# A change to a kernel

A Trainium2 kernel in Tile for eight cores. Each change is traced through the code before it is run; then its result is given, and at the end why.

## The inputs

From the reference program:

~~~python
D_MODEL = 1024
BATCH = 1
SEQ = 256
DEPTH = 2
HEAD_DIM = 64
N_MIXERS = 4
N_HEADS = D_MODEL // (N_MIXERS * HEAD_DIM)
W_A = N_HEADS * HEAD_DIM
W_B = N_HEADS * HEAD_DIM
W_C = N_HEADS * HEAD_DIM
W_D = N_HEADS * HEAD_DIM
D_MIX = W_A + W_B + W_C + W_D
IN_COLS = 3 * W_A + 2 * W_B + 3 * W_C + 3 * W_D
MOBA_BLOCK = 256
MOBA_TOPK = 3
MOBA_Q_CHUNK = 32
SGU_CHUNK = 128
CONV_WIDTH = 3
DILATED_PATTERNS = ((128, 1), (512, 4), (2048, 16))
D_FF = 2816
N_EXPERTS = 8
TOP_K = 2
MOE_BLOCK = 256
N_DENSE = (DEPTH + 1) // 2
N_MOE = DEPTH // 2
RMS_EPS = 1e-6
LN_EPS = 1e-5
ATTN_SCALE = HEAD_DIM ** -0.5
kernel_name = 'hybrid_moba_sgu_conv_dilated_moe_block'
_drawn_inputs = setup_float32
def setup_float32(seed: int = 0) -> dict:
    key = jax.random.key(0)
    ks = jax.random.split(key, 18)
    def nrm(k, shape, scale):
        return jax.random.normal(k, shape, jnp.float32) * scale
    return {
        'x': nrm(ks[0], (BATCH, SEQ, D_MODEL), 1.0),
        'g_mix': 1.0 + nrm(ks[1], (DEPTH, D_MODEL), 0.02),
        'w_in': nrm(ks[2], (DEPTH, D_MODEL, IN_COLS), D_MODEL ** -0.5),
        'sgu_ln_g': 1.0 + nrm(ks[3], (DEPTH, W_B), 0.02),
        'sgu_w': nrm(ks[4], (DEPTH, N_HEADS, SGU_CHUNK, SGU_CHUNK), SGU_CHUNK ** -0.5),
        'sgu_b': nrm(ks[5], (DEPTH, N_HEADS, SGU_CHUNK), 0.02),
        'conv_w': nrm(ks[6], (DEPTH, CONV_WIDTH, W_C), CONV_WIDTH ** -0.5),
        'w_out': nrm(ks[7], (DEPTH, D_MIX, D_MODEL), D_MIX ** -0.5),
        'g_ffn': 1.0 + nrm(ks[8], (DEPTH, D_MODEL), 0.02),
        'dense_w_gate': nrm(ks[9], (N_DENSE, D_MODEL, D_FF), D_MODEL ** -0.5),
        'dense_w_up': nrm(ks[10], (N_DENSE, D_MODEL, D_FF), D_MODEL ** -0.5),
        'dense_w_down': nrm(ks[11], (N_DENSE, D_FF, D_MODEL), D_FF ** -0.5),
        'router_w': nrm(ks[12], (N_MOE, D_MODEL, N_EXPERTS), D_MODEL ** -0.5),
        'moe_w_gate': nrm(ks[13], (N_MOE, N_EXPERTS, D_MODEL, D_FF), D_MODEL ** -0.5),
        'moe_w_up': nrm(ks[14], (N_MOE, N_EXPERTS, D_MODEL, D_FF), D_MODEL ** -0.5),
        'moe_w_down': nrm(ks[15], (N_MOE, N_EXPERTS, D_FF, D_MODEL), D_FF ** -0.5),
        'g_final': 1.0 + nrm(ks[16], (D_MODEL,), 0.02),
    }
def setup_float32(seed=0):
    import zlib
    import numpy as np
    out = dict(_drawn_inputs(seed))
    spreads = {}
    factors = {'sgu_ln_g': 3.694, 'sgu_b': 3.52, 'g_final': 2.862}
    for name, (base, spread) in spreads.items():
        noise = np.random.default_rng([zlib.crc32(name.encode()), seed]).standard_normal(out[name].shape)
        drawn = base * np.exp(spread * noise) if base else spread * noise
        out[name] = __import__('jax').numpy.asarray(drawn.astype(out[name].dtype))
    for name, factor in factors.items():
        out[name] = (out[name] * factor).astype(out[name].dtype)
    return out
def setup_inputs():
    return {k: jnp.asarray(v).astype(jnp.bfloat16) for k, v in setup_float32(0).items()}
~~~

## The kernel

This version passes the check below.

~~~python
import numpy as np
import concourse.bass as bass
from concourse import mybir
BF = mybir.dt.bfloat16
F32 = mybir.dt.float32
I32 = mybir.dt.int32
ACTF = mybir.ActivationFunctionType
ALU = mybir.AluOpType
AX = mybir.AxisListType
ALL = ("core_a", "core_b", "hbm")
CAP = 88
NL = [1.6, 1.9, 4.5, 1.6, 1.6, 2.2, 5.5, 5.0, 3.3]
NEG = -1.0e30
GC1 = 0.044715 ** 0.5
def input_shard_spec():
    return {
        "conv_w": (None, None, ALL),
        "sgu_ln_g": (None, ALL),
        "w_out": (None, None, ALL),
        "dense_w_gate": (None, None, ALL),
        "dense_w_up": (None, None, ALL),
        "dense_w_down": (None, ALL, None),
        "moe_w_gate": (None, ALL, None, None),
        "moe_w_up": (None, ALL, None, None),
        "moe_w_down": (None, ALL, None, None),
    }
def _tables():
    i = np.arange(256)[:, None]
    j = np.arange(256)[None, :]
    d = i - j
    causal = d >= 0
    cnt_d = (causal & (d <= 128)).astype(int) + (causal & (d % 4 == 0)) + (causal & (d % 16 == 0))
    per_core = np.zeros((8, 128, 384 + 8), np.float32)
    for c in range(8):
        cnt = causal.astype(int) if c < 4 else cnt_d
        b = np.where(cnt > 0, np.log(np.maximum(cnt, 1)), NEG).astype(np.float32)
        per_core[c, :, 0:128] = b[0:128, 0:128]
        per_core[c, :, 128:384] = b[128:256, :]
        per_core[c, :, 384 + c] = 1.0
    return per_core
class InOrder:
    def __init__(self, tc, eng):
        self._tc, self._eng = tc, eng
    def __getattr__(self, name):
        f = getattr(self._eng, name)
        if not callable(f):
            return f
        def call(*a, **k):
            r = f(*a, **k)
            if hasattr(r, "ins"):
                self._tc.keep_in_program_order(r)
            return r
        return call
def kernel(tc, ins, outs):
    nc = tc.nc
    V, S, G, T, Y = (InOrder(tc, e) for e in (nc.vector, nc.scalar, nc.gpsimd, nc.tensor, nc.sync))
    GROUP = [list(range(8))]
    t_core = nc.inline_tensor(_tables(), name="tab_core")
    SYNC = mybir.DependencyInfo(mybir.DependencyClass.Sync, mybir.DependencyReason.DATA)
    def after(dma, inst):
        if inst is not None:
            tc.add_manual_dep(dma.ins, inst.ins.name, SYNC, reason="pace")
    with tc.sbuf_pool(name="sb", bufs=1) as sb, tc.psum_pool(name="ps", bufs=1) as ps, \
            tc.sbuf_pool(name="wk", bufs=1) as wk:
        x_tok = sb.tile([128, 2, 1024], BF, name="x_tok", tag="B")
        gr = sb.tile([16, 128], BF, name="gr")
        gr2 = sb.tile([16, 128], BF, name="gr2")
        wi = [sb.tile([128, 8, 352], BF, name=f"wi{l}", tag=f"m{5 + l}") for l in range(2)]
        core = sb.tile([128, 392], F32, name="core")
        bias = core[:, 0:384]
        emask = core[:, 384:392]
        wsg2 = sb.tile([128, 2, 128], BF, name="wsg2")
        bsr = sb.tile([1, 2, 128], BF, name="bsr")
        cw2 = sb.tile([32, 2, 3], BF, name="cw2")
        lngb = sb.tile([128, 2, 32], BF, name="lngb")
        wo_t = sb.tile([128, 2, 8, 128], BF, name="wo", tag="wo")
        wo = [wo_t[:, 0], wo_t[:, 1]]
        grow = sb.tile([1, 2, 128], BF, name="grow")
        rtr = sb.tile([128, 8], BF, name="rtr")
        wgu = sb.tile([128, 2, 8, 352], BF, name="wgu", tag="m1")
        wg, wu = wgu[:, 0], wgu[:, 1]
        wd = sb.tile([128, 3, 1024], BF, name="wd", tag="m2")
        mg = sb.tile([128, 8, 2816], BF, name="mg")
        mu = sb.tile([128, 8, 2816], BF, name="mu")
        onesb = sb.tile([128, 512], BF, name="onesb")
        onesf_t = sb.tile([128, 128], F32, name="onesf")
        onesf = onesf_t[:]
        ident = sb.tile([128, 128], BF, name="ident")
        identf_t = sb.tile([128, 128], F32, name="identf")
        identf = identf_t[:]
        tri = sb.tile([128, 128], BF, name="tri")
        triu_t = sb.tile([128, 128], F32, name="triu")
        triu = triu_t[:]
        negh = sb.tile([128, 2], F32, name="negh")
        iot = sb.tile([128, 256], F32, name="iot")
        gallf = sb.tile([128, 4, 8], F32, name="gallf")
        halfr = sb.tile([1, 32], BF, name="halfr")
        resid = sb.tile([128, 256], F32, name="resid0", tag="r0")
        gslf = sb.tile([128, 4], F32, name="gslf")
        rtrf = sb.tile([128, 8], F32, name="rtrf")
        dcw = sb.tile([32, 6, 32], BF, name="dcw")
        lngf = sb.tile([128, 2, 32], F32, name="lngf")
        wT = [sb.tile([128, 128], BF, name=f"wT{l}") for l in range(2)]
        scr = sb.tile([128, 4], F32, name="scr")
        def warm(n):
            pd = ps.tile([128, 512], F32, name="pd", tag="pd")
            for _ in range(n):
                T.matmul(pd[:], onesb[:, 0:128], onesb[:], start=True, stop=True)
        xr = ins["x"][0].rearrange("(t p) d -> p t d", p=128)
        Y.dma_start(out=x_tok[:, 0, :], in_=xr[:, 0, :])
        Y.dma_start(out=gr[0:16, :], in_=ins["g_mix"][:].rearrange("l (t p) -> (l t) p", p=128))
        Y.dma_start(out=x_tok[:, 1, :], in_=xr[:, 1, :])
        pid = Y.partition_id()
        tpid = T.partition_id()
        def wi_parts(l, E, p, names, put=None):
            put = put or (lambda us, o, i: E.dma_start(out=o, in_=i))
            w = ins["w_in"][l].rearrange("(t p) d -> p t d", p=128)
            hb = p * 64 + (p // 4) * 1792
            if "v" in names:
                for t in range(0, 8, 4):
                    put(0.22, wi[l][:, t:t + 4, 192:224], w[:, t:t + 4, bass.ds(p * 32 + 1024, 32)])
            if "a" in names:
                for n in (2, 0, 1):
                    put(0.73, wi[l][:, :, n * 64:(n + 1) * 64], w[:, :, bass.ds(hb + n * 256, 64)])
            if "u" in names:
                put(0.45, wi[l][:, :, 224:256], w[:, :, bass.ds(p * 32 + 768, 32)])
                for n in range(3):
                    put(0.45, wi[l][:, :, 256 + 32 * n:288 + 32 * n],
                        w[:, :, bass.ds(p * 32 + 1280 + 256 * n, 32)])
        def load_wo(l, put=lambda us, o, i: Y.dma_start(out=o, in_=i)):
            w = ins["w_out"][l]
            put(0.36, wo[l][0:64, 0:4, :], w[0:256].rearrange("(r p) c -> p r c", p=64))
            put(0.36, wo[l][0:64, 4:8, :], w[768:1024].rearrange("(r p) c -> p r c", p=64))
            put(0.36, wo[l][64:96, :, :], w[256:512].rearrange("(r p) c -> p r c", p=32))
            put(0.36, wo[l][96:128, :, :], w[512:768].rearrange("(r p) c -> p r c", p=32))
        wi_parts(0, Y, pid, "au")
        Y.dma_start(out=core[:], in_=t_core[bass.ds(pid, 1)].rearrange("o p f -> p (o f)"))
        load_wo(0)
        for w_, nm in ((wg, "dense_w_gate"), (wu, "dense_w_up")):
            for k in range(0, 8, 2):
                Y.dma_start(out=w_[:, k:k + 2, :], in_=ins[nm][0].rearrange("(t p) d -> p t d", p=128)[:, k:k + 2, :])
        mgs = ins["moe_w_gate"][0, 0].rearrange("(t p) f -> p t f", p=128)
        mus = ins["moe_w_up"][0, 0].rearrange("(t p) f -> p t f", p=128)
        mds = ins["moe_w_down"][0, 0].rearrange("(i p) c -> p i c", p=128)
        queue = []
        def later(us, out, in_):
            queue.append((us, out, in_))
        for j in range(3):
            m = 128 if j < 2 else 96
            later(0.8, wd[0:m, j, :], ins["dense_w_down"][0][j * 128:j * 128 + m, :])
        wi_parts(1, None, pid, "vau", later)
        load_wo(1, later)
        for a in range(0, 2816, 704):
            for k in range(8):
                for (o, i) in ((mg, mgs), (mu, mus)):
                    later(0.55, o[:, k, a:a + 704], i[:, k, a:a + 704])
        def pump(us, inst=None):
            first = True
            while queue and us > 0:
                t, o, i = queue.pop(0)
                us -= t
                d = Y.dma_start(out=o, in_=i)
                if first:
                    after(d, inst)
                first = False
        pump(NL[0])
        V.memset(onesb[:], 1.0)
        G.affine_select(out=ident[:], in_=onesb[:, 0:128], pattern=[[-1, 128]], compare_op=ALU.is_equal, fill=0.0, base=0, channel_multiplier=1)
        V.memset(onesf, 1.0)
        gpid = G.partition_id()
        wi_parts(0, G, gpid, "v")
        G.affine_select(out=identf_t[:], in_=onesf, pattern=[[-1, 128]], compare_op=ALU.is_equal, fill=0.0, base=0, channel_multiplier=1)
        G.memset(negh[:], -0.5)
        for l in range(2):
            G.dma_start(out=cw2[:, l, :], in_=ins["conv_w"][l].rearrange("k c -> c k"), allow_slow_non_contiguous=True)
        G.dma_start(out=lngb[:], in_=ins["sgu_ln_g"][:].unsqueeze(0).broadcast_to([128, 2, 32]))
        V.memset(scr[:], 0.0)
        V.memset(halfr[:], 0.5)
        S.activation(scr[:, 0:1], scr[:, 0:1], ACTF.Exp)
        warm(4)
        ss0 = wk.tile([128, 2], F32, name="ss0")
        junk = sb.tile([128, 1024], BF, name="junk", tag="A")
        junk2 = sb.tile([128, 1024], BF, name="junk2", tag="m0")
        pgr = ps.tile([128, 32], BF, name="pgr", tag="p2")
        xT0 = sb.tile([128, 8, 256], BF, name="xT0", tag="m3")
        px = [ps.tile([128, 4, 256], BF, name=f"px{q}", tag=f"p{q}") for q in range(2)]
        def xtrans(t):
            for k in range(8):
                T.transpose(px[k // 4][:, k % 4, t * 128:(t + 1) * 128], x_tok[:, t, k * 128:(k + 1) * 128], ident[:])
        S.activation(junk[:], x_tok[:, 0, :], ACTF.Square, scale=1.0 / 32.0, accum_out=ss0[:, 0:1])
        xtrans(0)
        T.transpose(pgr[:, 0:16], gr[0:16, :], ident[0:16, 0:16])
        xtrans(1)
        pxs = ps.tile([128, 256], BF, name="pxs", tag="p5")
        for t in range(2):
            T.transpose(pxs[:, t * 128:(t + 1) * 128], x_tok[:, t, bass.ds(tpid * 128, 128)], ident[:])
        warm(2)
        V.tensor_copy(gallf[:, 0:2].rearrange("p a b -> p (a b)"), pgr[:, 0:16])
        V.tensor_tensor_reduce(junk2[:], x_tok[:, 1, :], x_tok[:, 1, :], 1.0 / 1024.0, 0.0, ALU.mult, ALU.add, ss0[:, 1:2])
        rstd0 = wk.tile([128, 2], F32, name="rstd")
        V.tensor_scalar(rstd0[:], ss0[:], 1e-6, None, ALU.add)
        G.tensor_tensor(rstd0[:], rstd0[:], negh[:], ALU.pow)
        for k in range(8):
            if k % 4 < 2:
                S.activation(xT0[:, k, :], px[k // 4][:, k % 4, :], ACTF.Copy, scale=gallf[:, 0, k:k + 1])
            else:
                V.tensor_scalar(xT0[:, k, :], px[k // 4][:, k % 4, :], gallf[:, 0, k:k + 1], None, ALU.mult)
        S.copy(resid[:], pxs[:])
        G.dma_start(out=wsg2[:], in_=ins["sgu_w"][:, bass.ds(gpid // 2, 1)].rearrange("l o p f -> p (l o) f"))
        G.dma_start(out=gr2[:], in_=ins["g_ffn"][:].rearrange("l (t p) -> (l t) p", p=128))
        G.dma_start(out=bsr[:], in_=ins["sgu_b"][:, bass.ds(gpid // 2, 1), :].rearrange("l o f -> o l f"))
        G.affine_select(out=triu_t[:], in_=onesf, pattern=[[1, 128]], compare_op=ALU.is_ge, fill=0.0, base=0, channel_multiplier=-1)
        def late_loads():
            G.dma_start(out=grow[:, 0, :], in_=ins["g_ffn"][1:2, bass.ds(gpid * 128, 128)])
            G.dma_start(out=grow[:, 1, :], in_=ins["g_final"][bass.ds(gpid * 128, 128)].unsqueeze(0))
            G.dma_start(out=rtr[:], in_=ins["router_w"][0, bass.ds(gpid * 128, 128), :])
            G.affine_select(out=tri[:], in_=onesb[:, 0:128], pattern=[[1, 128]], compare_op=ALU.is_gt, fill=0.0, base=0, channel_multiplier=-1)
            G.iota(iot[:], [[1, 256]], base=0, channel_multiplier=0, allow_small_or_imprecise_dtypes=True)
        def consts_mixer():
            V.tensor_tensor(dcw[:], ident[0:32, 0:32].unsqueeze(1).broadcast_to([32, 6, 32]),
                            cw2[:].rearrange("p l k -> p (l k)").unsqueeze(2).broadcast_to([32, 6, 32]), ALU.mult)
            V.tensor_scalar(lngf[:], lngb[:], 0.25, None, ALU.mult)
        def consts_w():
            pt = ps.tile([128, 2, 128], BF, name="ptr", tag="prb")
            for l in range(2):
                T.transpose(pt[:, l, :], wsg2[:, l, :], ident[:])
            return pt
        def consts_resid():
            pg2 = ps.tile([128, 16], BF, name="pg2", tag="p5")
            T.transpose(pg2[:], gr2[:], ident[0:16, 0:16])
            V.tensor_copy(gallf[:, 2:4].rearrange("p a b -> p (a b)"), pg2[:])
            gm = wk.tile([128, 4, 8], F32, name="gm")
            G.tensor_tensor(gm[:], gallf[:], emask.unsqueeze(1).broadcast_to([128, 4, 8]), ALU.mult)
            V.tensor_reduce(gslf[:], gm[:], axis=AX.X, op=ALU.add)
        rst = [sb.tile([128, 8, 4], F32, name=f"rst{l}") for l in range(2)]
        ry = [sb.tile([128, 8, 256], BF, name="ry0", tag="A"), sb.tile([128, 8, 256], BF, name="ry1")]
        rx = [sb.tile([128, 8, 256], BF, name="rx0", tag="B"), sb.tile([128, 8, 256], BF, name="rx1")]
        rss = [sb.tile([128, 8, 2], F32, name=f"rss{n}") for n in range(2)]
        rpart = sb.tile([128, 8, 256], BF, name="rpart", tag="m0")
        rxt = sb.tile([128, 8, 2, 128], BF, name="rxt")
        rlg = sb.tile([128, 8, 18], F32, name="rlg")
        rfs = sb.tile([128, 8, 2], F32, name="rfs")
        rdm = sb.tile([128, 8, 4], F32, name="rdm")
        rfin = sb.tile([128, 8, 2, 128], BF, name="rfin")
        bufs = [rdm, rfin, *rst, *ry, *rx, *rss, rpart, rxt, rlg, rfs]
        NS = 2 + 2 + 2 + 2 + 1 + 2 + 3 + 2 + 1
        with tc.collective(replica_groups=GROUP, shared_outs=[b[:] for b in bufs], sems=NS) as cc:
            sems = list(cc.sems)
            def gather(dst, src):
                s = sems.pop(0)
                inc = cc.remote_dma_broadcast_einops(dst, src, remote_sem=s, repeat="R p f -> S p R f")
                cc.wait_inc(s, inc, acquire=[dst])
            def bcast(r):
                dg = wk.tile([128, 2, 128], F32, name="dg")
                pb = ps.tile([128, 256], F32, name="prb", tag="prb")
                for t in range(2):
                    V.tensor_scalar(dg[:, t, :], identf, r[:, t:t + 1], None, ALU.mult)
                    T.matmul(pb[:, t * 128:(t + 1) * 128], onesf, dg[:, t, :], start=True, stop=True)
                return pb
            def send_x(n, psum, resid_in, gcol, resid_out, rg, nload):
                xg = wk.tile([128, 256], BF, name="xg")
                i = V.scalar_tensor_tensor(xg[:], psum[:], gslf[:, gcol:gcol + 1], rg[:], ALU.mult, ALU.add)
                gather(rx[n][:], xg[:])
                V.tensor_tensor(resid_out[:], psum[:], resid_in[:], ALU.add)
                sq = wk.tile([128, 256], BF, name="sq")
                S.activation(sq[:], resid_out[:], ACTF.Square)
                warm(3)
                pss = ps.tile([128, 2], F32, name="pss", tag="p0")
                for t in range(2):
                    T.matmul(pss[:, t:t + 1], sq[:, t * 128:(t + 1) * 128], onesb[:, 0:1], start=True, stop=True)
                ss = wk.tile([128, 2], F32, name="ss")
                i = V.tensor_scalar(ss[:], pss[:], 1.0 / 1024.0, 0.125e-6, ALU.mult, ALU.add)
                gather(rss[n][:], ss[:])
                pump(nload, i)
            def scaled_resid(r, gcol):
                rg = wk.tile([128, 256], F32, name="rg", tag="rg")
                V.tensor_scalar(rg[:], r[:], gslf[:, gcol:gcol + 1], None, ALU.mult)
                return rg
            def recv_rstd(n):
                s = wk.tile([128, 2], F32, name="ssr")
                V.tensor_reduce(s[:], rss[n][:].rearrange("p R t -> p t R"), axis=AX.X, op=ALU.add)
                r = wk.tile([128, 2], F32, name="rstd")
                G.tensor_tensor(r[:], s[:], negh[:], ALU.pow)
                return r
            def z_matmuls(l, xT):
                W = wi[l]
                ptk = ps.tile([128, 2, 96], F32, name="ptk", tag="p2")
                for t in range(2):
                    for k in range(8):
                        T.matmul(ptk[:, t, :], xT[:, k, t * 128:(t + 1) * 128], W[:, k, 128:224], start=k == 0, stop=k == 7)
                pqk = ps.tile([128, 256], F32, name="pqk", tag="p3")
                for k in range(8):
                    T.matmul(pqk[:], W[:, k, 0:128], xT[:, k, :], start=k == 0, stop=k == 7)
                return ptk, pqk
            def z2_matmuls(l, xT):
                pz2 = ps.tile([128, 256], F32, name="pz2", tag="p4")
                for k in range(8):
                    T.matmul(pz2[:], wi[l][:, k, 224:352], xT[:, k, :], start=k == 0, stop=k == 7)
                return pz2
            def mixer(l, xT, ptk, pqk, rstd, nload, nmid):
                rb = bcast(rstd)
                pz2 = z2_matmuls(l, xT)
                zv = wk.tile([128, 2, 32], F32, name="zv")
                qv = wk.tile([128, 2, 32], F32, name="qv")
                vB = wk.tile([128, 2, 32], F32, name="vB")
                st = wk.tile([128, 4], F32, name="st")
                jk = wk.tile([128, 32], F32, name="jk")
                kT = wk.tile([64, 256], BF, name="kT")
                qT = wk.tile([64, 256], BF, name="qT")
                for t in range(2):
                    V.tensor_scalar(zv[:, t, :], ptk[:, t, 64:96], rstd[:, t:t + 1], None, ALU.mult)
                S.activation(qv[:], zv[:], ACTF.Square, scale=GC1)
                i = V.scalar_tensor_tensor(qv[:], qv[:], 1.0, zv[:], ALU.add, ALU.mult)
                S.activation(qv[:], qv[:], ACTF.Tanh, scale=0.7978845608028654)
                S.copy(rbs[:], rb[:])
                for t in range(2):
                    V.scalar_tensor_tensor(vB[:, t, :], qv[:, t, :], 1.0, zv[:, t, :], ALU.add, ALU.mult, accum_out=st[:, t:t + 1])
                for t in range(2):
                    V.tensor_tensor_reduce(jk[:], vB[:, t, :], vB[:, t, :], 1.0, 1024.0 * 0.125e-5, ALU.mult, ALU.add, st[:, 2 + t:3 + t])
                gather(rst[l][:], st[:])
                pump(nmid, i)
                V.tensor_tensor(kT[:], pqk[64:128, :], rbs[64:128, :], ALU.mult)
                V.scalar_tensor_tensor(qT[:], pqk[0:64, :], 0.125, rbs[0:64, :], ALU.mult, ALU.mult)
                psc = ps.tile([128, 384], F32, name="psc", tag="p5")
                T.matmul(psc[:, 0:128], qT[:, 0:128], kT[:, 0:128], start=True, stop=True)
                T.matmul(psc[:, 128:384], qT[:, 128:256], kT[:, :], start=True, stop=True)
                if l == 0:
                    warm(3)
                    ptw = consts_w()
                    warm(4)
                else:
                    warm(6)
                z2 = wk.tile([128, 256], F32, name="z2")
                V.tensor_tensor(z2[:], pz2[:], rbs[:], ALU.mult)
                uq = wk.tile([128, 256], F32, name="uq")
                S.activation(uq[0:32, :], z2[0:32, :], ACTF.Square, scale=GC1)
                sc = wk.tile([128, 384], F32, name="sc", tag="u4")
                nm = wk.tile([128, 2], F32, name="nm")
                pr = wk.tile([128, 384], BF, name="pr")
                zz = wk.tile([128, 2], F32, name="zz")
                dz = wk.tile([128, 2, 128], BF, name="dz")
                rz = wk.tile([128, 2], F32, name="rz")
                vA = wk.tile([128, 2, 64], BF, name="vA")
                for t, (a, b) in enumerate([(0, 128), (128, 384)]):
                    V.tensor_tensor_reduce(sc[:, a:b], psc[:, a:b], bias[:, a:b], -1.0, 3.0e38, ALU.add, ALU.min,
                                           nm[:, t:t + 1])
                    S.activation(pr[:, a:b], sc[:, a:b], ACTF.Exp, scale=-1.0, bias=nm[:, t:t + 1],
                                 accum_out=zz[:, t:t + 1])
                if l == 0:
                    consts_mixer()
                zc = wk.tile([32, 258], BF, name="zc")
                G.memset(zc[:, 0:2], 0.0)
                V.tensor_tensor(zc[:, 2:258], z2[64:96, :], z2[96:128, :], ALU.mult)
                V.scalar_tensor_tensor(uq[0:32, :], uq[0:32, :], 1.0, z2[0:32, :], ALU.add, ALU.mult)
                for t in range(2):
                    S.activation(vA[:, t, :], ptk[:, t, 0:64], ACTF.Copy, scale=rstd[:, t:t + 1])
                S.activation(uq[0:32, :], uq[0:32, :], ACTF.Tanh, scale=0.7978845608028654)
                sm = wk.tile([128, 4], F32, name="sm")
                V.tensor_reduce(sm[:], rst[l][:].rearrange("p R t -> p t R"), axis=AX.X, op=ALU.add)
                va = wk.tile([128, 2], F32, name="va")
                V.scalar_tensor_tensor(va[:], sm[:, 0:2], -1.0 / 262144.0, sm[:, 0:2], ALU.mult, ALU.mult)
                V.scalar_tensor_tensor(va[:], sm[:, 2:4], 1.0 / 1024.0, va[:], ALU.mult, ALU.add)
                rs = wk.tile([128, 2], F32, name="rs")
                G.tensor_tensor(rs[:], va[:], negh[:], ALU.pow)
                mean = wk.tile([128, 2], F32, name="mean")
                V.tensor_scalar(mean[:], sm[:, 0:2], 1.0 / 256.0, None, ALU.mult)
                V.reciprocal(rz[:], zz[:])
                for t in range(2):
                    V.tensor_scalar(dz[:, t, :], ident[:], rz[:, t:t + 1], None, ALU.mult)
                pyy = ps.tile([128, 256], F32, name="pyy", tag="p1")
                for k in range(3):
                    T.matmul(pyy[96:128, :], dcw[:, l * 3 + k, :], zc[:, k:k + 256], start=k == 0, stop=k == 2)
                warm(3)
                ppt = ps.tile([128, 384], F32, name="ppt", tag="p0")
                T.matmul(ppt[:, 0:128], pr[:, 0:128], dz[:, 0, :], start=True, stop=True)
                T.matmul(ppt[:, 128:256], pr[:, 128:256], dz[:, 1, :], start=True, stop=True)
                T.matmul(ppt[:, 256:384], pr[:, 256:384], dz[:, 1, :], start=True, stop=True)
                pT = wk.tile([128, 384], BF, name="pT")
                S.copy(pT[:], ppt[:])
                yT = wk.tile([128, 256], BF, name="yT")
                T.matmul(pyy[0:64, 0:128], vA[:, 0, :], pT[:, 0:128], start=True, stop=True)
                T.matmul(pyy[0:64, 128:256], vA[:, 0, :], pT[:, 128:256], start=True, stop=False)
                T.matmul(pyy[0:64, 128:256], vA[:, 1, :], pT[:, 256:384], start=False, stop=True)
                vn = wk.tile([128, 2, 32], BF, name="vn")
                for t in range(2):
                    V.scalar_tensor_tensor(vn[:, t, :], vB[:, t, :], mean[:, t:t + 1], lngf[:, l, :], ALU.subtract, ALU.mult)
                ws = wk.tile([128, 2, 128], BF, name="ws")
                if l == 0:
                    for n in range(2):
                        V.tensor_tensor(wT[n][:], ptw[:, n, :], triu, ALU.mult)
                V.tensor_scalar(ws[:, 0, :], wT[l][:], rs[:, 0:1], None, ALU.mult)
                S.activation(ws[:, 1, :], wT[l][:], ACTF.Copy, scale=rs[:, 1:2])
                gu = wk.tile([128, 256], F32, name="gu")
                V.scalar_tensor_tensor(gu[64:96, :], uq[0:32, :], 1.0, z2[0:32, :], ALU.add, ALU.mult)
                psv = ps.tile([128, 256], F32, name="psv", tag="p2")
                for t in range(2):
                    T.matmul(psv[64:96, t * 128:(t + 1) * 128], halfr[:], bsr[:, l, :], start=True, stop=False)
                    T.matmul(psv[64:96, t * 128:(t + 1) * 128], vn[:, t, :], ws[:, t, :], start=False, stop=True)
                S.copy(yT[0:64, :], pyy[0:64, :])
                V.tensor_tensor(yT[96:128, :], pyy[96:128, :], z2[32:64, :], ALU.mult)
                i = V.tensor_tensor(yT[64:96, :], psv[64:96, :], gu[64:96, :], ALU.mult)
                gather(ry[l][:], yT[:])
                pump(nload, i)
            rbs = sb.tile([128, 256], F32, name="rbs")
            z0 = z_matmuls(0, xT0)
            mixer(0, xT0, *z0, rstd0, NL[1], 0)
            consts_resid()
            late_loads()
            rg0 = scaled_resid(resid, 2)
            S.activation(scr[:, 1:2], scr[:, 1:2], ACTF.Silu)
            warm(7)
            px1 = ps.tile([128, 256], F32, name="px1", tag="p2")
            for R in range(8):
                T.matmul(px1[:], wo[0][:, R, :], ry[0][:, R, :], start=R == 0, stop=R == 7)
            resid1 = sb.tile([128, 256], F32, name="resid1", tag="r1")
            send_x(0, px1, resid, 2, resid1, rg0, NL[2])
            warm(2)
            def ffn_mm(j, p):
                m = 128 if j < 2 else 96
                pgu = ps.tile([128, 2, 256], F32, name="pgu", tag=p)
                for n, w in enumerate((wg, wu)):
                    for k in range(8):
                        T.matmul(pgu[0:m, n, :], w[:, k, j * 128:j * 128 + m], rx[0][:, k, :], start=k == 0, stop=k == 7)
                return pgu
            def ffn_act(j, pgu):
                m = 128 if j < 2 else 96
                gs = wk.tile([128, 2, 256], F32, name="gs", tag="u1")
                V.tensor_tensor(gs[0:m, 0, :], pgu[0:m, 0, :], rbs[0:m], ALU.mult)
                sl = wk.tile([128, 256], F32, name="sl", tag="u3", bufs=2)
                S.activation(sl[0:m], gs[0:m, 0, :], ACTF.Silu)
                V.tensor_tensor(gs[0:m, 1, :], pgu[0:m, 1, :], rbs[0:m], ALU.mult)
                at = wk.tile([128, 256], BF, name="at", bufs=2)
                i = V.tensor_tensor(at[0:m], sl[0:m], gs[0:m, 1, :], ALU.mult)
                return at, i
            def ffn_down(j, at):
                m = 128 if j < 2 else 96
                for c in range(8):
                    T.matmul(pac[c // 2][:, c % 2, :], wd[0:m, j, c * 128:(c + 1) * 128], at[0:m, :],
                             start=j == 0 and c % 2 == 0, stop=j == 2 and c % 2 == 1)
            rstd1 = recv_rstd(0)
            pg0 = ffn_mm(0, "p3")
            rb1 = bcast(rstd1)
            pg1 = ffn_mm(1, "p4")
            S.copy(rbs[:], rb1[:])
            pac = [ps.tile([128, 2, 256], F32, name=f"pac{n}", tag=("p0", "p1", "p2", "pd")[n]) for n in range(4)]
            a0, i = ffn_act(0, pg0)
            pump(NL[3], i)
            ffn_down(0, a0)
            pg2 = ffn_mm(2, "p5")
            a1, i = ffn_act(1, pg1)
            ffn_down(1, a1)
            a2, i = ffn_act(2, pg2)
            pump(NL[4], i)
            ffn_down(2, a2)
            fpart = sb.tile([128, 8, 256], BF, name="fpart", tag="A")
            S.activation(scr[:, 2:3], scr[:, 2:3], ACTF.Exp)
            for n in range(4):
                if n % 2:
                    i = V.tensor_copy(fpart[:, 2 * n:2 * n + 2, :], pac[n][:])
                else:
                    S.copy(fpart[:, 2 * n:2 * n + 2, :], pac[n][:])
            s_ = sems.pop(0)
            inc = cc.remote_dma_broadcast_einops(rpart[:], fpart[:], remote_sem=s_, rearrange="R p S f -> S p R f")
            cc.wait_inc(s_, inc, acquire=[rpart[:]])
            pump(NL[5], i)
            rg1 = scaled_resid(resid1, 1)
            gbf = sb.tile([128, 2, 128], F32, name="gbf")
            pgb = ps.tile([128, 256], F32, name="pgb", tag="p3")
            T.matmul(pgb[:], onesb[0:1, 0:128], grow[:].rearrange("o a b -> o (a b)"), start=True, stop=True)
            S.copy(gbf[:].rearrange("p a b -> p (a b)"), pgb[:])
            G.tensor_copy(rtrf[:], rtr[:])
            G.tensor_scalar(rtrf[:], rtrf[:], gslf[:, 3:4], None, ALU.mult)
            warm(6)
            px2 = ps.tile([128, 256], F32, name="px2", tag="p2")
            for R in range(8):
                T.matmul(px2[:], ident[:], rpart[:, R, :], start=R == 0, stop=R == 7)
            resid2 = sb.tile([128, 256], F32, name="resid2", tag="r0")
            send_x(1, px2, resid1, 1, resid2, rg1, NL[6])
            res2t = sb.tile([128, 2, 128], F32, name="res2t", tag="r2")
            prt = ps.tile([128, 256], F32, name="prt", tag="p1")
            for t in range(2):
                T.transpose(prt[:, t * 128:(t + 1) * 128], resid2[:, t * 128:(t + 1) * 128], identf)
            S.copy(res2t[:].rearrange("p t c -> p (t c)"), prt[:])
            warm(3)
            rstd2 = recv_rstd(1)
            z1 = z_matmuls(1, rx[1])
            mixer(1, rx[1], *z1, rstd2, NL[8], NL[7])
            warm(7)
            px3T = ps.tile([128, 256], F32, name="px3T", tag="p3")
            for R in range(8):
                T.matmul(px3T[:], wo[1][:, R, :], ry[1][:, R, :], start=R == 0, stop=R == 7)
            px3 = ps.tile([128, 2, 128], F32, name="px3", tag="p2")
            def px3_mm(t):
                for R in range(8):
                    T.matmul(px3[:, t, :], ry[1][:, R, t * 128:(t + 1) * 128], wo[1][:, R, :], start=R == 0, stop=R == 7)
            px3_mm(0)
            x3T = wk.tile([128, 256], F32, name="x3T", tag="rg")
            V.tensor_tensor(x3T[:], px3T[:], resid2[:], ALU.add)
            sq3 = wk.tile([128, 256], BF, name="sq")
            S.activation(sq3[:], x3T[:], ACTF.Square)
            plg = ps.tile([128, 18], F32, name="plg", tag="p0")
            for t in range(2):
                T.matmul(plg[:, t * 8:(t + 1) * 8], x3T[:, t * 128:(t + 1) * 128], rtrf[:], start=True, stop=True)
            for t in range(2):
                T.matmul(plg[:, 16 + t:17 + t], sq3[:, t * 128:(t + 1) * 128], onesb[:, 0:1], start=True, stop=True)
            px3_mm(1)
            lgs = wk.tile([128, 18], F32, name="lgs")
            V.tensor_copy(lgs[:, 0:16], plg[:, 0:16])
            i = V.tensor_scalar(lgs[:, 16:18], plg[:, 16:18], 1.0 / 1024.0, 0.125e-6, ALU.mult, ALU.add)
            gather(rlg[:], lgs[:])
            pump(1e9, i)
            x3 = sb.tile([128, 2, 128], F32, name="x3", tag="r1")
            V.tensor_tensor(x3[:], px3[:], res2t[:], ALU.add)
            xg3 = sb.tile([128, 2, 128], BF, name="xg3")
            i = V.tensor_tensor(xg3[:], x3[:], gbf[:, 0, :].unsqueeze(1).broadcast_to([128, 2, 128]), ALU.mult)
            gather(rxt[:].rearrange("p R t c -> p R (t c)"), xg3[:].rearrange("p t c -> p (t c)"))
            MD = [(0, 2, "m5"), (2, 4, "m3"), (4, 7, "m2"), (7, 12, "m1"), (12, 18, "m0"), (18, 20, "m6"), (20, 22, "A")]
            md = {}
            for (a, b, tg) in MD:
                t_ = sb.tile([128, b - a, 1024], BF, name=f"md{a}", tag=tg)
                for f in range(a, b):
                    md[f] = t_[:, f - a, :]
                if a < 20:
                    for f in range(a, b):
                        Y.dma_start(out=md[f], in_=mds[:, f, :])
                else:
                    for h in range(0, 1024, 512):
                        Y.dma_start(out=t_[:, :, h:h + 512], in_=mds[:, a:b, h:h + 512])
            warm(7)
            lsum = wk.tile([128, 18], F32, name="lsum")
            V.tensor_reduce(lsum[:], rlg[:].rearrange("p R t -> p t R"), axis=AX.X, op=ALU.add)
            rstd3 = wk.tile([128, 2], F32, name="rstd3")
            G.tensor_tensor(rstd3[:], lsum[:, 16:18], negh[:], ALU.pow)
            m8 = wk.tile([128, 2, 8], F32, name="m8")
            sel8 = wk.tile([128, 2, 8], BF, name="sel8")
            dd = wk.tile([128, 2, 9], F32, name="dd")
            so = wk.tile([128, 2], F32, name="so")
            jk8 = wk.tile([128, 8], F32, name="jk8")
            for t in range(2):
                V.max(m8[:, t, :], lsum[:, t * 8:(t + 1) * 8])
            V.tensor_tensor(sel8[:], lsum[:, 0:16].rearrange("p (t e) -> p t e", t=2),
                            m8[:, :, 1:2].broadcast_to([128, 2, 8]), ALU.is_ge)
            prk = ps.tile([128, 3, 8], F32, name="prk", tag="p5")
            T.matmul(prk[:, 0, :], tri[:], sel8[:, 0, :], start=True, stop=True)
            T.matmul(prk[:, 1, :], tri[:], sel8[:, 1, :], start=True, stop=False)
            T.matmul(prk[:, 1, :], onesb[:, 0:128], sel8[:, 0, :], start=False, stop=True)
            T.matmul(prk[:, 2, :], onesb[:, 0:128], sel8[:, 0, :], start=True, stop=False)
            T.matmul(prk[:, 2, :], onesb[:, 0:128], sel8[:, 1, :], start=False, stop=True)
            warm(4)
            ro = wk.tile([128, 2], F32, name="ro")
            for t in range(2):
                V.tensor_tensor_reduce(jk8[:], sel8[:, t, :], emask, 1.0, 0.0, ALU.mult, ALU.add, so[:, t:t + 1])
            V.tensor_tensor(so[:], so[:], rstd3[:], ALU.mult)
            for t in range(2):
                V.tensor_tensor_reduce(jk8[:], prk[:, t, :], emask, 1.0, 0.0, ALU.mult, ALU.add, ro[:, t:t + 1])
            def take(s0, m):
                P = wk.tile([128, 2, m], BF, name="P" if m == CAP else "Po")
                for t in range(2):
                    V.tensor_scalar(P[:, t, :], iot[:, s0:s0 + m], ro[:, t:t + 1], so[:, t:t + 1], ALU.is_equal, ALU.mult)
                hg = wk.tile([128, 8, m], BF, name="hg" if m == CAP else "hgo", tag="u4" if m == CAP else "hgo")
                nb = 4 if m == CAP else 2
                for q in range(8 // nb):
                    ph = ps.tile([128, nb, m], F32, name="ph", tag=f"p{q % 2}")
                    for k in range(nb):
                        for t in range(2):
                            T.matmul(ph[:, k, :], rxt[:, q * nb + k, t, :], P[:, t, :], start=t == 0, stop=t == 1)
                    if q % 2 == 0:
                        V.tensor_copy(hg[:, q * nb:(q + 1) * nb, :], ph[:])
                    else:
                        S.copy(hg[:, q * nb:(q + 1) * nb, :], ph[:])
                return hg
            hg0 = take(0, CAP)
            rank = sb.tile([128, 2, 8], F32, name="rank")
            V.tensor_copy(rank[:], prk[:, 0:2, :])
            cnt_f = wk.tile([128, 1], F32, name="cnt_f")
            V.tensor_reduce(cnt_f[:], prk[:, 2, :], axis=AX.X, op=ALU.max)
            cnt_i = wk.tile([128, 1], I32, name="cnt_i")
            V.tensor_copy(cnt_i[:], cnt_f[:])
            for t in range(2):
                V.tensor_scalar(dd[:, t, 0:8], lsum[:, t * 8:(t + 1) * 8], m8[:, t, 0:1], rstd3[:, t:t + 1], ALU.subtract, ALU.mult)
                V.tensor_scalar(dd[:, t, 8:9], m8[:, t, 1:2], m8[:, t, 0:1], rstd3[:, t:t + 1], ALU.subtract, ALU.mult)
            S.activation(dd[:], dd[:], ACTF.Exp)
            S.activation(scr[:, 3:4], scr[:, 3:4], ACTF.Silu)
            den = wk.tile([128, 2], F32, name="den")
            V.tensor_scalar(den[:], dd[:, :, 8], 1.0, None, ALU.add)
            V.reciprocal(den[:], den[:])
            gate = sb.tile([128, 2, 8], F32, name="gate")
            for t in range(2):
                V.scalar_tensor_tensor(gate[:, t, :], dd[:, t, 0:8], den[:, t:t + 1], sel8[:, t, :], ALU.mult, ALU.mult)
            SC = sb.tile([CAP, 8, 256], BF, name="SC", tag="B")
            def scatter_cols(s0, m, R):
                pgr_ = wk.tile([128, 2, 128], BF, name="PG", bufs=4)
                for t in range(2):
                    V.tensor_scalar(pgr_[:, t, 0:m], iot[:, s0:s0 + m], rank[:, t, R:R + 1], gate[:, t, R:R + 1],
                                    ALU.is_equal, ALU.mult)
                return pgr_
            def scatter_trans(q, pgs, m):
                pt = ps.tile([m, 4, 256], BF, name="pgt", tag="prb")
                for r in range(4):
                    for t in range(2):
                        T.transpose(pt[:, r, t * 128:(t + 1) * 128], pgs[r][:, t, 0:m], ident[:])
                return pt
            FG = [(0, 4), (4, 8), (8, 12), (12, 16), (16, 20), (20, 22)]
            def exchange(dst, src):
                s = sems.pop(0)
                inc = cc.remote_dma_broadcast_einops(dst, src, remote_sem=s, rearrange="R p S f -> S p R f")
                cc.wait_inc(s, inc, acquire=[dst])
            def combine(pm, parts):
                for t in range(2):
                    n = 0
                    for (sc_, d) in parts:
                        for R in range(8):
                            i = T.matmul(pm[:, t, :], sc_[:, R, t * 128:(t + 1) * 128], d[:, R, :], start=n == 0,
                                     stop=n == 8 * len(parts) - 1)
                            n += 1
                return i
            act = wk.tile([128, 22, CAP], BF, name="act", tag="u1")
            pgs = []
            for fi, (a, b) in enumerate(FG):
                nt = b - a
                pg = ps.tile([128, 4, CAP], F32, name="pg", tag=f"p{2 + 2 * (fi % 2)}")
                pu = ps.tile([128, 4, CAP], F32, name="pu", tag=f"p{3 + 2 * (fi % 2)}")
                for (pp, w) in ((pg, mg), (pu, mu)):
                    for j in range(nt):
                        for k in range(8):
                            T.matmul(pp[:, j, :], w[:, k, (a + j) * 128:(a + j + 1) * 128], hg0[:, k, :],
                                     start=k == 0, stop=k == 7)
                sg = wk.tile([128, 4, CAP], F32, name="sg", tag="u3", bufs=2)
                S.activation(sg[:, 0:nt, :], pg[:, 0:nt, :], ACTF.Silu)
                V.tensor_tensor(act[:, a:b, :], sg[:, 0:nt, :], pu[:, 0:nt, :], ALU.mult)
                q = fi // 2
                if fi in (0, 2):
                    pgs = [scatter_cols(0, CAP, q * 4 + r) for r in range(4)]
                elif fi in (1, 3):
                    pt = scatter_trans(q, pgs, CAP)
                    if q == 0:
                        V.tensor_copy(SC[:, 0:4, :], pt[:])
                    else:
                        S.copy(SC[:, 4:8, :], pt[:])
            py = [ps.tile([128, 4, CAP], F32, name=f"py{h}", tag=f"p{h}") for h in range(2)]
            def down(f, h):
                for c in range(4):
                    T.matmul(py[h][:, c, :], md[f][:, (4 * h + c) * 128:(4 * h + c + 1) * 128], act[:, f, :],
                             start=f == 0 and c == 0, stop=f == 21 and c == 3)
            for f in range(20):
                down(f, 0)
                down(f, 1)
                if f >= 17:
                    warm(1)
            ysl = wk.tile([128, 8, CAP], BF, name="ysl", tag="u4")
            pyt = [ps.tile([CAP, 4, 128], BF, name=f"pyt{h}", tag=f"p{2 + h}") for h in range(2)]
            yv = wk.tile([CAP, 8, 128], BF, name="yv")
            for h in range(2):
                down(20, h)
                down(21, h)
                S.copy(ysl[:, 4 * h:4 * h + 2, :], py[h][:, 0:2, :])
                V.tensor_copy(ysl[:, 4 * h + 2:4 * h + 4, :], py[h][:, 2:4, :])
            for h in range(2):
                for c in range(4):
                    T.transpose(pyt[h][:, c, :], ysl[:, 4 * h + c, :], ident[:])
                S.copy(yv[:, 4 * h:4 * h + 2, :], pyt[h][:, 0:2, :])
                V.tensor_copy(yv[:, 4 * h + 2:4 * h + 4, :], pyt[h][:, 2:4, :])
            dst0 = ry[1][0:CAP, :, 0:128]
            exchange(dst0, yv[:])
            warm(2)
            pm0 = ps.tile([128, 2, 128], F32, name="pm", tag="pd")
            last = combine(pm0, [(SC, dst0)])
            SL = 256 - CAP
            slots = [(CAP, 128), (CAP + 128, SL - 128)]
            lds, (cnt,) = nc.values_load_multi_w_load_instructions(cnt_i[0:1, 0:1], min_val=0, max_val=256)
            for ld in lds:
                if ld.ins.engine == last.ins.engine:
                    tc.add_manual_dep(ld.ins, last.ins.name,
                                      mybir.DependencyInfo(mybir.DependencyClass.NoSync, mybir.DependencyReason.DATA),
                                      reason="order")
            with tc.If(cnt > CAP):
                hgo = take(CAP, SL)
                pyo = [[ps.tile([m, 512], F32, name=f"pyo{n}{h}", tag=("p0", "p1", "p4", "p5")[2 * n + h]) for h in range(2)]
                       for n, (_, m) in enumerate(slots)]
                for f in range(22):
                    pg = ps.tile([128, SL], F32, name="pgo", tag="p2")
                    pu = ps.tile([128, SL], F32, name="puo", tag="p3")
                    for (pp, w) in ((pg, mg), (pu, mu)):
                        for k in range(8):
                            T.matmul(pp[:], w[:, k, f * 128:(f + 1) * 128], hgo[:, k, :], start=k == 0, stop=k == 7)
                    sgo = wk.tile([128, SL], F32, name="sgo", tag="rg")
                    S.activation(sgo[:], pg[:], ACTF.Silu)
                    ao = wk.tile([128, SL], BF, name="ao")
                    V.tensor_tensor(ao[:], sgo[:], pu[:], ALU.mult)
                    for n, (a, m) in enumerate(slots):
                        for h in range(2):
                            T.matmul(pyo[n][h][:], ao[:, a - CAP:a - CAP + m], md[f][:, h * 512:(h + 1) * 512],
                                     start=f == 0, stop=f == 21)
                pmo = ps.tile([128, 2, 128], F32, name="pmo", tag="p2")
                parts = []
                for n, (a, m) in enumerate(slots):
                    yo = wk.tile([128, 8, 128], BF, name="yo", tag="yv")
                    V.tensor_copy(yo[0:m, 0:4, :].rearrange("p a b -> p (a b)"), pyo[n][0][:])
                    S.copy(yo[0:m, 4:8, :].rearrange("p a b -> p (a b)"), pyo[n][1][:])
                    d = rx[1][0:m, :, n * 128:(n + 1) * 128]
                    exchange(d, yo[0:m])
                    sco = (wk if n else sb).tile([128, 8, 256], BF, name="sco", tag="u1" if n else "wo")
                    for q in range(2):
                        pt = scatter_trans(q, [scatter_cols(a, m, R) for R in range(q * 4, q * 4 + 4)], m)
                        V.tensor_copy(sco[0:m, q * 4:q * 4 + 4, :], pt[:])
                    parts.append((sco[0:m], d))
                combine(pmo, parts)
                V.tensor_tensor(x3[:], x3[:], pmo[:], ALU.add)
            gather(rdm[:], scr[:])
            x4 = sb.tile([128, 2, 128], F32, name="x4", tag="r2")
            V.tensor_tensor(x4[:], pm0[:], x3[:], ALU.add)
            x4g = sb.tile([128, 2, 128], BF, name="x4g")
            fs = wk.tile([128, 2], F32, name="fs")
            jk3 = wk.tile([128, 128], F32, name="jk3")
            jk4 = wk.tile([128, 128], F32, name="jk4")
            S.activation(jk3[:], x4[:, 0, :], ACTF.Square, scale=1.0 / 32.0, accum_out=fs[:, 0:1])
            V.tensor_tensor_reduce(jk4[:], x4[:, 1, :], x4[:, 1, :], 1.0 / 1024.0, 0.0, ALU.mult, ALU.add, fs[:, 1:2])
            gather(rfs[:], fs[:])
            V.tensor_tensor(x4g[:], x4[:], gbf[:, 1, :].unsqueeze(1).broadcast_to([128, 2, 128]), ALU.mult)
            gather(rfin[:].rearrange("p R t c -> p R (t c)"), x4g[:].rearrange("p t c -> p (t c)"))
            fsum = wk.tile([128, 2], F32, name="fsum")
            V.tensor_reduce(fsum[:], rfs[:].rearrange("p R t -> p t R"), axis=AX.X, op=ALU.add)
            V.tensor_scalar(fsum[:], fsum[:], 1e-6, None, ALU.add)
            rf = wk.tile([128, 2], F32, name="rf")
            G.tensor_tensor(rf[:], fsum[:], negh[:], ALU.pow)
            ot = sb.tile([128, 2, 8, 128], BF, name="ot", tag="B")
            V.tensor_scalar(ot[:, 0], rfin[:, :, 0, :], rf[:, 0:1], None, ALU.mult)
            od = outs[0][0].rearrange("(t p) (R c) -> p t R c", p=128, c=128)
            Y.dma_start(out=od[:, 0], in_=ot[:, 0])
            S.activation(ot[:, 1, 0:4], rfin[:, 0:4, 1, :], ACTF.Copy, scale=rf[:, 1:2])
            V.tensor_scalar(ot[:, 1, 4:8], rfin[:, 4:8, 1, :], rf[:, 1:2], None, ALU.mult)
            Y.dma_start(out=od[:, 1], in_=ot[:, 1])
~~~

## The check

Each version is built for the chip and then run in the instruction-level simulator with its race detector on. The run must end, and the outputs must be finite and agree with the reference within bounds. A version can fail by a data race, a semaphore race, a deadlock, NaN or inf, wrong values, a read of memory that it has not written, or a refusal by the build. The simulator fills memory that was never written with NaN and refuses most reads of bytes that still belong to an earlier tile. Tile gives a tile its slot at its first write; tiles of one tag take their slots in the order in which the code first writes them, while other ready work may be reordered; a deadlock over slots is found when the kernel is built.

## Change 1, to the kernel above

~~~diff
--- before.py
+++ after.py
@@ -9,7 +9,7 @@
 AX = mybir.AxisListType
 ALL = ("core_a", "core_b", "hbm")
 CAP = 88
-NL = [1.6, 1.9, 4.5, 1.6, 1.6, 2.2, 5.5, 5.0, 3.3]
+NL = [2.4, 2.4, 11.5, 0, 0, 2.2, 3.8, 5.5, 3.8]
 NEG = -1.0e30
 GC1 = 0.044715 ** 0.5
 def input_shard_spec():
@@ -75,6 +75,7 @@
         lngb = sb.tile([128, 2, 32], BF, name="lngb")
         wo_t = sb.tile([128, 2, 8, 128], BF, name="wo", tag="wo")
         wo = [wo_t[:, 0], wo_t[:, 1]]
+        xs_tok = sb.tile([128, 2, 128], BF, name="xs_tok")
         grow = sb.tile([1, 2, 128], BF, name="grow")
         rtr = sb.tile([128, 8], BF, name="rtr")
         wgu = sb.tile([128, 2, 8, 352], BF, name="wgu", tag="m1")
@@ -111,7 +112,6 @@
         Y.dma_start(out=gr[0:16, :], in_=ins["g_mix"][:].rearrange("l (t p) -> (l t) p", p=128))
         Y.dma_start(out=x_tok[:, 1, :], in_=xr[:, 1, :])
         pid = Y.partition_id()
-        tpid = T.partition_id()
         def wi_parts(l, E, p, names, put=None):
             put = put or (lambda us, o, i: E.dma_start(out=o, in_=i))
             w = ins["w_in"][l].rearrange("(t p) d -> p t d", p=128)
@@ -191,10 +191,7 @@
         xtrans(0)
         T.transpose(pgr[:, 0:16], gr[0:16, :], ident[0:16, 0:16])
         xtrans(1)
-        pxs = ps.tile([128, 256], BF, name="pxs", tag="p5")
-        for t in range(2):
-            T.transpose(pxs[:, t * 128:(t + 1) * 128], x_tok[:, t, bass.ds(tpid * 128, 128)], ident[:])
-        warm(2)
+        warm(3)
         V.tensor_copy(gallf[:, 0:2].rearrange("p a b -> p (a b)"), pgr[:, 0:16])
         V.tensor_tensor_reduce(junk2[:], x_tok[:, 1, :], x_tok[:, 1, :], 1.0 / 1024.0, 0.0, ALU.mult, ALU.add, ss0[:, 1:2])
         rstd0 = wk.tile([128, 2], F32, name="rstd")
@@ -205,7 +202,7 @@
                 S.activation(xT0[:, k, :], px[k // 4][:, k % 4, :], ACTF.Copy, scale=gallf[:, 0, k:k + 1])
             else:
                 V.tensor_scalar(xT0[:, k, :], px[k // 4][:, k % 4, :], gallf[:, 0, k:k + 1], None, ALU.mult)
-        S.copy(resid[:], pxs[:])
+        G.tensor_copy(xs_tok[:], x_tok[:, :, bass.ds(gpid * 128, 128)])
         G.dma_start(out=wsg2[:], in_=ins["sgu_w"][:, bass.ds(gpid // 2, 1)].rearrange("l o p f -> p (l o) f"))
         G.dma_start(out=gr2[:], in_=ins["g_ffn"][:].rearrange("l (t p) -> (l t) p", p=128))
         G.dma_start(out=bsr[:], in_=ins["sgu_b"][:, bass.ds(gpid // 2, 1), :].rearrange("l o f -> o l f"))
@@ -228,6 +225,10 @@
         def consts_resid():
             pg2 = ps.tile([128, 16], BF, name="pg2", tag="p5")
             T.transpose(pg2[:], gr2[:], ident[0:16, 0:16])
+            pt = ps.tile([128, 256], BF, name="ptr2", tag="p3")
+            for t in range(2):
+                T.transpose(pt[:, t * 128:(t + 1) * 128], xs_tok[:, t, :], ident[:])
+            S.copy(resid[:], pt[:])
             V.tensor_copy(gallf[:, 2:4].rearrange("p a b -> p (a b)"), pg2[:])
             gm = wk.tile([128, 4, 8], F32, name="gm")
             G.tensor_tensor(gm[:], gallf[:], emask.unsqueeze(1).broadcast_to([128, 4, 8]), ALU.mult)
@@ -501,19 +502,19 @@
             plg = ps.tile([128, 18], F32, name="plg", tag="p0")
             for t in range(2):
                 T.matmul(plg[:, t * 8:(t + 1) * 8], x3T[:, t * 128:(t + 1) * 128], rtrf[:], start=True, stop=True)
+            px3_mm(1)
             for t in range(2):
                 T.matmul(plg[:, 16 + t:17 + t], sq3[:, t * 128:(t + 1) * 128], onesb[:, 0:1], start=True, stop=True)
-            px3_mm(1)
             lgs = wk.tile([128, 18], F32, name="lgs")
             V.tensor_copy(lgs[:, 0:16], plg[:, 0:16])
             i = V.tensor_scalar(lgs[:, 16:18], plg[:, 16:18], 1.0 / 1024.0, 0.125e-6, ALU.mult, ALU.add)
             gather(rlg[:], lgs[:])
-            pump(1e9, i)
             x3 = sb.tile([128, 2, 128], F32, name="x3", tag="r1")
             V.tensor_tensor(x3[:], px3[:], res2t[:], ALU.add)
             xg3 = sb.tile([128, 2, 128], BF, name="xg3")
             i = V.tensor_tensor(xg3[:], x3[:], gbf[:, 0, :].unsqueeze(1).broadcast_to([128, 2, 128]), ALU.mult)
             gather(rxt[:].rearrange("p R t c -> p R (t c)"), xg3[:].rearrange("p t c -> p (t c)"))
+            pump(1e9, i)
             MD = [(0, 2, "m5"), (2, 4, "m3"), (4, 7, "m2"), (7, 12, "m1"), (12, 18, "m0"), (18, 20, "m6"), (20, 22, "A")]
             md = {}
             for (a, b, tg) in MD:
~~~

### Trace

1. The hunks in order.
 - `NL` gets new budgets for `pump`. This changes how many queued weight loads go out at most calls.
 - `xs_tok` is a new tile in pool `sb`, [128, 2, 128] BF, with a tag of its own and one buffer.
 - `tpid = T.partition_id()` goes.
 - `pxs` (bank tag p5) and its two dynamic transposes go, and `warm(2)` becomes `warm(3)` on tag pd.
 - `S.copy(resid[:], pxs[:])` becomes `G.tensor_copy(xs_tok[:], x_tok[:, :, bass.ds(gpid * 128, 128)])`.
 - `consts_resid` gains `ptr2` (tag p3), two transposes and the copy into `resid`.
 - `px3_mm(1)` moves ahead of the two sum-of-squares matmuls into `plg`.
 - `pump(1e9, i)` moves behind the `rxt` gather.

2. `NL`: is every queued tile written before the code reads it? The queue starts with three `wd` pieces of 0.8. `pump(2.4)` runs 2.4, 1.6, 0.8, about 0, so all three `wd` pieces go. `mixer(0)` has `nmid` 0, so nothing goes there. Its final `pump(2.4)` sends v at 0.22 twice and a at 0.73 three times: 2.4, 2.18, 1.96, 1.23, 0.5, -0.23. `send_x(0)` with 11.5 sends four u pieces (1.8) and four `wo[1]` pieces (1.44), leaving 8.26, and then 16 pieces of `mg`/`mu` at 0.55. `wd` precedes `ffn_down(0)`, and `wi[1]` and `wo[1]` precede `z_matmuls(1)`. The two zero budgets skip the `while`. `pump(1e9)` empties the rest before `FG` reads `mg`. This closes.

3. `xs_tok` costs 2*128*2 = 512 bytes per partition. Is there room? The kernel is packed tightly by shared tags, so the total is formed, with each slot padded to 32 bytes.
 - Large `sb` slots: `mg`+`mu` 90112, m1 11264, m2 6144, m5+m6 11264, m0 12288, m3 4096, A 4096, B 4096, wo 4096. Together 147456.
 - Exchange tiles: `ry1`, `rx1`, `rxt`, `rfin` 16384, `rlg` 576, `rst` 256, `rss` 128, `rdm` 128, `rfs` 64. Together 17536, running 164992.
 - Constants: `core` 1568, `onesb` 1024, `onesf` 512, `ident` 256, `identf` 512, `tri` 256, `triu` 512, `iot` 1024, `negh` 32, `halfr` 64. Together 5760, running 170752.
 - Small parameters: `gr`+`gr2` 512, `wsg2` 512, `bsr` 512, `cw2` 32, `lngb` 128, `grow` 512, `rtr` 32, `gallf` 128, `gslf` 32, `rtrf` 32, `dcw` 384, `lngf` 256, `wT` 512, `scr` 32. Together 3616, running 174368.
 - r0, r1, r2 3072, `rbs` 1024, `gbf` 1024, `xg3` 512, `x4g` 512, `rank` 64, `gate` 64. Together 6272. Pool `sb` holds 180640.

4. Pool `wk`, same padding.
 - `ss0` 32, `rstd` 32, `dg` 1024, `xg` 512, `sq` 512, `ss` 32, `rg` 1024, `ssr` 32: 3200.
 - `zv`, `qv`, `vB` 768, `st` 32, `jk` 128, `kT`, `qT` 1024, `z2` 1024, `uq` 1024: 4000, running 7200.
 - u4 1536, `nm` 32, `pr` 768, `zz` 32, `dz` 512, `rz` 32, `vA` 256, `zc` 544: 3712, running 10912.
 - `sm`, `va`, `rs`, `mean` 128, `pT` 768, `yT` 512, `vn` 128, `ws` 512, `gu` 1024, `gm` 128: 3200, running 14112.
 - u1 4096 (set by `sco`), u3 2*1408 = 2816, `at` 1024: 7936, running 22048.
 - `lgs` 96, `lsum` 96, `rstd3` 32, `m8` 64, `sel8` 32, `dd` 96, `so` 32, `jk8` 32, `ro` 32: 512, running 22560.
 - `P` 352, `Po` 672, `hgo` 2688, `cnt_f`, `cnt_i` 64, `den` 32, `PG` 2048, `yv` 2048, `ao` 352: 8256, running 30816.
 - `fs` 32, `jk3`, `jk4` 1024, `fsum` 32, `rf` 32: 1120. Pool `wk` holds 31936.

5. The old total is 180640 + 31936 = 212576. The Trainium skill's SBUF page gives 224 KiB active less 16 KiB of DMA descriptor scratch, so 208 KiB = 212992. The old kernel fits with 416 bytes free. With `xs_tok` the total is 213088, which is 96 bytes over. Does the diff free any SBUF? `pxs` was PSUM, and no SBUF tile is dropped or shrunk. Could tags default to something that merges slots? `wT0` and `wT1` live together from a single expression with one buffer, so slots follow the names as counted. The padding unit matters here: about 60 small tiles carry it, and unpadded sizes would fit. The stated padding of 32 bytes per partition gives the overflow.

6. `G.tensor_copy(xs_tok[:], ...)`: both operands are in SBUF, which GpSimd may access, and `gpid * 128` peaks at 896, so the slice ends at 1024. `x_tok` is fully loaded by two DMAs. Its B slot passes to `rx0`; the new reader delays that release but does not depend on it. No cycle.

7. `consts_resid`: `ptr2` takes p3 after `pqk`, whose last readers are the `kT` and `qT` lines in `mixer`. The next p3 tile is `pgu` from `ffn_mm(0, "p3")`, after the `resid` copy. Transposes of BF data into a BF PSUM tile have even unit-step runs. `S.copy(resid[:], pt[:])` is traced before `scaled_resid(resid, 2)`, the first reader of `resid`. Bank p5 holds `pg2`, a different bank. The values equal the old transposes.

8. `px3_mm(1)` moved: `px3` is on p2 and `plg` on p0, so no `start` clears the other's bits. Inside `px3`, the t=0 group finishes before t=1 starts. Inside `plg`, each matmul is a complete group. This closes.

9. `pump(1e9, i)` moved: `i` is now the `xg3` multiply, which waits for nothing that the late loads produce. The loads to `mg`/`mu` remain ahead of the `MD` loads on the same queue and ahead of all reads. No cycle appears.

10. Everything about data flow, banks and ordering closes. The one open place is space: 213088 bytes against 212992, met at build before any run. The doubt is the narrowness of 96 bytes and its reliance on the padding unit. The forecast is a refusal of the build for lack of SBUF.

Verdict before the run: the build refuses it (chance of passing: 30 in 100).

### Result

The version was refused by the build.

~~~text
ValueError: Not enough space for pool "wk" with 31.1875 kb per partition, max_allocated=0 in MemoryType.SB. There was 30.9375 kb per partition left
Pool allocated at kernel.py:80
~~~

## Trying a fix

Step 5 found this overflow. The message's 31.1875 kb is step 4's 31936 bytes for `wk`; the 30.9375 kb left is 31680, so 256 bytes are missing, not 96. `xs_tok` needs an existing slot; `r2` stays unused until `res2t`, long after `consts_resid`.

~~~diff
--- before.py
+++ after.py
@@ -76,5 +76,5 @@
         wo_t = sb.tile([128, 2, 8, 128], BF, name="wo", tag="wo")
         wo = [wo_t[:, 0], wo_t[:, 1]]
-        xs_tok = sb.tile([128, 2, 128], BF, name="xs_tok")
+        xs_tok = sb.tile([128, 2, 128], BF, name="xs_tok", tag="r2")
         grow = sb.tile([1, 2, 128], BF, name="grow")
         rtr = sb.tile([128, 8], BF, name="rtr")
~~~

The 512 bytes of `xs_tok` fit in the 1024-byte slot `r2`, so `wk` gets 32192 bytes for its 31936, as before the change. The new slot order is `xs_tok`, `res2t`, `x4`; the transposes that release `xs_tok` need nothing from `res2t`, so no cycle follows. The remaining risk is a second fault hidden by the build error, in the moved `pump` or the Pool copy with a register offset; both look sound. Chance of passing: 88 in 100.

The patched version passed the check.

The pass confirms that 512 bytes fewer in `sb` are enough for the build, and that reusing slot `r2` brings no race or deadlock; the patched version was not run on a chip. The patch cures the fault and gives up no part of the change. The one order that it adds, `res2t` after the last read of `xs_tok`, falls much later. Slot `r1` was another place, untested. No hunk was tested alone.

## Why change 1 failed

Space in SBUF decides this case. By the tile model, with one buffer per tag, a tile whose tag nothing else uses takes a slot of its own, and tiles of one tag share a slot as large as the largest of them. Pool `wk` is allocated after `sb`, from what `sb` leaves. Before the change a reserve of 256 bytes protected these lines; `pxs`, which the change removed, lay in PSUM and gave nothing back.

On a chip. The build refuses this version, so no program exists and nothing reaches a chip.

The trace in hindsight. The forecast was right, by the right cause. Steps 3 to 5 decided it. Step 4's total for `wk` was exact, which settles the doubt over the padding unit.

Step 5 is false in "96 bytes over": the true shortfall is 256 bytes. Its "416 bytes free" is false too: the kernel before the change had 256. Both are off by 160 bytes on the side of what `sb` leaves, and step 10 repeats the wrong figures as "213088 bytes against 212992" and "96 bytes". Step 5's "about 60 small tiles carry it" is too high as well: about 30 of the printed tiles have a size that is not a multiple of 32 bytes, though unpadded sizes would indeed fit. The printed tiles of `sb` do recount to 180640, and the message does not say where the 160 bytes lie.

Steps 2 and 6 to 9 found no second fault. The patched version keeps those lines and passed the check.

To carry over. When a change to a nearly full kernel adds an SBUF tile with a tag of its own, or a tile larger than the slot of the tag that it shares, add up every SBUF pool in padded bytes. Removed PSUM tiles give back no SBUF.
